# A change to a kernel

A Trainium2 kernel in raw Bass. Each change is traced through the code before it is run; then its result is given, and at the end why.

## The inputs

From the reference program:

~~~python
D_MODEL = 1024
BATCH = 1
SEQ = 2048
DEPTH = 2
DEC_BATCH = 1
DEC_SEQ = 32
PAST_LEN = 1024
CHUNK = 64
N_HEADS = 16
HEAD_DIM = 64
N_KV_HEADS = 4
GQA_GROUP = N_HEADS // N_KV_HEADS
ATTN_WIDTH = N_HEADS * HEAD_DIM
KV_WIDTH = N_KV_HEADS * HEAD_DIM
WINDOW = 128
WINDOW_CHUNKS = WINDOW // CHUNK
POOL_WIDTH = D_MODEL
POOL_WINDOWS = (2, 4, 8, 16)
N_POOL_GROUPS = len(POOL_WINDOWS)
POOL_GROUP_WIDTH = POOL_WIDTH // N_POOL_GROUPS
POOL_HIST = max(POOL_WINDOWS) - 1
N_POOL_LAYERS = (DEPTH + 1) // 2
N_ATTN_LAYERS = DEPTH // 2
NORM_EPS = 1e-6
MASK_VALUE = -1e30
kernel_name = "chunk_streaming_pool_swa_hybrid_step"
_drawn_inputs = setup_inputs
def setup_inputs(seed: int = 0) -> dict:
    key = jax.random.key(seed)
    ks = jax.random.split(key, 18)
    nrm = jax.random.normal
    f32 = jnp.float32
    return {
        "x_prompt": nrm(ks[0], (BATCH, SEQ, D_MODEL), f32),
        "x_sample": nrm(ks[1], (DEC_BATCH, DEC_SEQ, D_MODEL), f32),
        "c_prompt": nrm(ks[2], (BATCH, D_MODEL), f32),
        "c_sample": nrm(ks[3], (DEC_BATCH, D_MODEL), f32),
        "cache_pool": nrm(ks[4], (N_POOL_LAYERS, DEC_BATCH, POOL_HIST, POOL_WIDTH), f32),
        "cache_k": nrm(ks[5], (N_ATTN_LAYERS, DEC_BATCH, min(WINDOW, PAST_LEN), N_KV_HEADS, HEAD_DIM), f32),
        "cache_v": nrm(ks[6], (N_ATTN_LAYERS, DEC_BATCH, min(WINDOW, PAST_LEN), N_KV_HEADS, HEAD_DIM), f32),
        "norm_g": 1.0 + 0.1 * nrm(ks[7], (DEPTH, D_MODEL), f32),
        "ada_w": 0.5 * D_MODEL ** -0.5 * nrm(ks[8], (DEPTH, D_MODEL, 3 * D_MODEL), f32),
        "ada_b": 0.02 * nrm(ks[9], (DEPTH, 3 * D_MODEL), f32),
        "pool_w_in": D_MODEL ** -0.5 * nrm(ks[10], (N_POOL_LAYERS, D_MODEL, 2 * POOL_WIDTH), f32),
        "pool_w_grp": POOL_GROUP_WIDTH ** -0.5 * nrm(ks[11], (N_POOL_LAYERS, N_POOL_GROUPS, POOL_GROUP_WIDTH, POOL_GROUP_WIDTH), f32),
        "pool_scale": 1.0 + 0.1 * nrm(ks[12], (N_POOL_LAYERS, POOL_WIDTH), f32),
        "pool_w_out": POOL_WIDTH ** -0.5 * nrm(ks[13], (N_POOL_LAYERS, POOL_WIDTH, D_MODEL), f32),
        "attn_w_in": D_MODEL ** -0.5 * nrm(ks[14], (N_ATTN_LAYERS, D_MODEL, 2 * ATTN_WIDTH + 2 * KV_WIDTH), f32),
        "attn_sinks": nrm(ks[15], (N_ATTN_LAYERS, N_HEADS), f32),
        "attn_w_out": ATTN_WIDTH ** -0.5 * nrm(ks[16], (N_ATTN_LAYERS, ATTN_WIDTH, D_MODEL), f32),
        "final_g": 1.0 + 0.1 * nrm(ks[17], (D_MODEL,), f32),
    }
def setup_inputs(seed=0):
    import zlib
    import numpy as np
    out = dict(_drawn_inputs(seed))
    spreads = {}
    factors = {'cache_pool': 2.731, 'pool_scale': 3.215, 'attn_sinks': 8.0}
    for name, (base, spread) in spreads.items():
        noise = np.random.default_rng([zlib.crc32(name.encode()), seed]).standard_normal(out[name].shape)
        drawn = base * np.exp(spread * noise) if base else spread * noise
        out[name] = __import__('jax').numpy.asarray(drawn.astype(out[name].dtype))
    for name, factor in factors.items():
        out[name] = (out[name] * factor).astype(out[name].dtype)
    return out
~~~

## The kernel

This version passes the check below. Parts that the changes do not touch are left out, as marked.

~~~python
from contextlib import ExitStack
import concourse.bass as bass
from concourse import mybir
F32 = mybir.dt.float32
F32R = mybir.dt.float32r
I32 = mybir.dt.int32
ALU = mybir.AluOpType
ACT = mybir.ActivationFunctionType
AX_X = mybir.AxisListType.X
P = 128
D_MODEL = 1024
KT = D_MODEL // P
SEQ = 2048
PART = 512
PARTS = SEQ // PART
SAMPLE = 32
COLS = PART + SAMPLE
TILES = PART // P
GROUPS = 4
WINDOWS = (2, 4, 8, 16)
HIST = 16
HEADS = 16
HEAD_DIM = 64
WINDOW = 128
EPS = 1e-6
BIG = 1e33
RING = 4
AHEAD = 2
LANDING = 8
CHUNKS = 3
FORE = 2
EARLY = 24
SHIFT = 2
LOWEST = -3e38
U_PROMPT = 2 * HIST
U_SAMPLE = U_PROMPT + PART + 2 * HIST
U_COLS = U_SAMPLE + SAMPLE
S_COLS = HIST + PART + HIST + SAMPLE
K_CACHE = WINDOW + PART
K_NEW = K_CACHE + WINDOW
K_COLS = K_NEW + SAMPLE
R_ADA_B, R_NORM, R_FINAL, R_POOL, R_C, R_ALL = 0, 48, 64, 72, 80, 96
def slope(h):
    return 2.0 ** (-8.0 * (h + 1) / HEADS)
def spans(c0, w):
    out = []
    if c0 < PART:
        out.append((c0, min(w, PART - c0), 0))
    if c0 + w > PART:
        s = max(c0, PART)
        out.append((s, c0 + w - s, 1))
    return out
class Schedule:
    def __init__(self):
        self.tiles, self.units, self.items, self.steps = [], [], [], []
        self.first_unit, self.last_unit = {}, {}
        self.mods = [(0, 1), (0, 0), (0, 2), (1, 1), (1, 0), (1, 2)]
        self.first = 2 * KT
# ... lines 59 to 75 left out
        self.slot, self.before, held, at = [], [], {}, 0
# ... lines 77 to 89 left out
        for st in steps:
# ... lines 91 to 100 left out
    def split_to(self, j):
        while self.splits <= j:
            self.steps.append(("W", self.splits))
            self.splits += 1
    def tile(self, name):
        self.tiles.append(name)
        return len(self.tiles) - 1
    def group(self, p, j, kind, **more):
        return [self.unit(p, j, kind, b, **more) for b in range(len(self.blocks(p)))]
    def unit(self, p, j, kind, b, **more):
        c0, w = self.blocks(p)[b]
        u = len(self.units)
        if kind == "out" and more["layer"] and len(self.opened) in self.extra_banks(p):
            bank = len(self.opened)
        else:
            bank = self.rotation
            self.rotation = (self.rotation + 1) % 3
        if kind == "out" and more["layer"]:
            self.opened.append(u)
        self.units.append(dict(u=u, s=self.stage, p=p, j=j, kind=kind, b=b, c0=c0, w=w, bank=bank, prev=self.last_in.get(bank), **more))
        self.last_in[bank] = u
        self.first_unit.setdefault(j, u)
        self.last_unit[j] = u
        return u
    def project(self, u, k_from=0, k_to=KT, split=None):
        self.steps.append(("U", u, k_from, k_to))
        if k_to == KT and self.units[u]["b"] == 0:
            self.split_to((self.units[u]["j"] if split is None else split) + AHEAD)
    def ada(self, count=1):
        for _ in range(count):
            i = self.ada_next
            self.ada_next += 1
            self.steps.append(("ADA", i))
            if i % KT == KT - 1:
                self.steps.append(("MR", i // KT))
    def early(self, p, n):
        if p:
            i = EARLY // 3 * (p - 1) + n
            self.steps.append(("FW", i))
    def early_out(self, p, n):
        if p:
            self.steps.append(("FS", EARLY // 3 * (p - 1) + n))
    def early_next(self, p, n):
        i = EARLY // 3 * (p - 1) + n + FORE
        if p and i < EARLY:
            self.steps.append(("FL", i))
    def extra_banks(self, p):
        return (3,) if p else (3, 4)
    def blocks(self, p):
        return [(0, COLS // 2), (COLS // 2, COLS // 2)] if p == 0 else [(0, PART)]
    def out_rows(self, p):
        return ([TILES] if p == 0 else []) + list(range(TILES))
    def pool(self, p):
        s = self.steps
        n_tok = TILES + (p == 0)
        opened = []
        if p == 0:
            self.ada(KT)
            for t in range(n_tok):
                s.extend([("XT", 0, t), ("XS", 0, t)])
                if t == 1:
                    s.append(("MT", 0))
            s.extend([("HS", 0, k) for k in range(4)])
            self.split_to(0)
            s.extend([("HS", 0, k) for k in range(4, KT)])
            self.split_to(1)
            s.append(("NA", 0, 0))
            tiles = [self.tile(("pin", i)) for i in range(2)]
            late = [self.unit(0, tiles[i], "u", 1, n=i, g=0, i=i) for i in range(2)]
            for i in range(2):
                s.append(("U", late[i], 0, KT))
                if i == 0:
                    s.append(("NB", 0))
                self.ada(KT // 2)
            s.extend([("MT", 1), ("SH", 0), ("HC",)])
            opened = [[self.unit(0, tiles[i], "u", 0, n=i, g=0, i=i)] for i in range(2)]
        def emit(us):
            for u in us:
                self.project(u)
                if opened and u == opened[0][0]:
                    s.extend([("E1", x) for x in late])
                if p and self.units[u]["n"] == 0:
                    s.append(("NA", p - 1, 1))
                s.append(("E1", u))
# ... lines 185 to 187 left out
        for g in range(GROUPS):
            for i in range(2):
                emit(opened[i] if g == 0 and opened else self.group(p, self.tile(("pin", 2 * g + i)), "u", n=2 * g + i, g=g, i=i))
                if i == 0:
                    self.early(p, 2 * g)
                else:
                    self.early_out(p, 2 * g)
                if g < 2 and i:
                    self.ada(2)
                if i == 1:
                    s.append(("PL", p, g, 0))
            late, lower = [], []
            for i in range(2):
                us = self.group(p, self.tile(("pin", KT + 2 * g + i)), "gate", n=KT + 2 * g + i, g=g, i=i)
# ... lines 202 to 210 left out
                if i == 0:
                    self.early_next(p, 2 * g)
                    self.early(p, 2 * g + 1)
                    s.extend(late + [("PQ", p, g, 1)])
                    late = []
                    if g < 2:
                        self.ada(2)
                    elif g == 3:
                        s.append(("MT", 2 + p))
                        if p == 2:
                            s.append(("SH", 1))
            j = self.tile(("grp", g))
# ... lines 223 to 232 left out
        behind = {}
# ... lines 234 to 243 left out
    def next_attention(self, p):
        heads = [("HS", PARTS + p, k) for k in range(KT)]
        return [[("XA", p)]], {3: heads[:2], 4: heads[2:4], 5: heads[4:6] + [("DG", p)], 6: heads[6:] + [("NB", PARTS + p)]}
    def out_units(self, name, layer, p, plan, behind):
        s = self.steps
        order, made = [], []
        def finish(u, k_from=0):
            self.project(u, k_from)
            s.append(("E1", u))
            if layer == 0 and self.units[u]["b"] == len(self.blocks(p)) - 1:
                if made:
                    s.append(("XM", p, made[-1]))
                made.append(self.units[u]["n"])
        top = 3 + len(self.extra_banks(p)) if layer else 3
        for n in range(KT):
            j = self.tile((name, n))
            us = self.group(p, j, "out", n=n, layer=layer)
            fresh = us if len(order) >= top else us[top - len(order):] if len(order) + len(us) > top else []
            before = len(order)
            order.extend(us)
            if before < top <= len(order):
                done = [0] * top
                for x in plan:
                    if isinstance(x, list):
                        s.extend(x)
                        continue
                    i, k0, k1 = x
                    s.append(("U", order[i], k0, k1))
                    done[i] = k1
                    if i == 0 and k0 == 0:
                        self.split_to(self.units[order[0]]["j"] + 3)
                for i in range(top):
                    finish(order[i], done[i])
                    if layer == 0:
                        self.split_to(j + AHEAD)
            for u in fresh:
                finish(u)
            s.extend(behind.get(n, []))
        if layer == 0:
            s.append(("XM", p, KT - 1))
    def attention(self, p):
# ... lines 285 to 287 left out
        queue, to_norm = [None, None, None], []
# ... lines 289 to 292 left out
        def item(g, hp, tiles):
            a = len(self.items)
            self.items.append(dict(a=a, p=p, g=g, hp=hp, tiles=tiles, sample=tiles == (4,)))
            return a
        def slot(a, evacs=(), before=(), after=()):
            first, second = [e for e in evacs if e[0] == "E1"], [e for e in evacs if e[0] == "E2"]
            out = list(before)
            if a is not None:
                if self.items[a]["tiles"][0] == 0 and (self.items[a]["g"], self.items[a]["hp"]) != (0, 0):
                    out.append(("BI", p, self.items[a]["g"], self.items[a]["hp"]))
                out.append(("S", a))
            c, b = queue[0], queue[1]
            out += [("PV", c)] if c is not None else []
            out += first + to_norm + second
            out += [("OG", c)] if c is not None else []
            out += [("TR", b), ("PH", b)] if b is not None else []
            out += [("SM", a)] if a is not None else []
            out += [("YH", c)] if c is not None else []
            out += [("EX", a)] if a is not None else []
            out += [("PLO", b)] if b is not None else []
            out += [("YL", c)] if c is not None else []
            to_norm[:] = [("SR", a)] if a is not None else []
            out += list(after)
            queue.append(a)
            queue.pop(0)
            return out
# ... lines 319 to 324 left out
        for g in range(GROUPS):
            n = 2 * KT + 5 * g
            for what, tile, kind, ks, more in (
# ... lines 328 to 334 left out
                us = self.group(p, self.tile(tile), kind, **more)
                for b, u in enumerate(us):
                    self.project(u)
                    at = places.get((what, b))
                    a = new[at] if at is not None and new else None
                    before = [("VT", p, g)] if (what, b) == (("q0", 0) if p else ("q1", 0)) else []
                    s.extend(slot(a, [(e, u) for e in ks], before, [("KS", p, g)] if what == "kv" and u == us[-1] else []))
                    if leave:
                        s.extend(leave.pop(0))
        tail = [new[at] for (what, b), at in places.items() if what in ("kv", "q0")]
        drain = [slot(a) for a in tail + [None, None, None]]
        plan = [(0, 0, 6), drain[0], (1, 0, 6), drain[1], (2, 0, 6), drain[2], (3, 0, 6)]
        if p == 0:
            plan += [drain[3], (4, 0, 6)]
        plan += [(0, 6, 7), drain[-1], (1, 6, 7), (2, 6, 7), (3, 6, 7)]
        behind = {}
        if p + 1 < PARTS:
            begin, behind = self.next_attention(p + 1)
            plan = begin + plan
        self.out_units("aout", 1, p, plan, behind)
        if p + 1 == PARTS:
            s.append(("NA", p, 2))
            for t in self.out_rows(p):
                s.append(("FT", p, t))
            for t in self.out_rows(p):
                s.append(("FO", p, t))
def trunk_kernel(nc, I, O):
    sched = Schedule()
    tiles, units, items, steps = sched.tiles, sched.units, sched.items, sched.steps
    with ExitStack() as ctx:
        def sb(name, shape, dt=F32):
            return ctx.enter_context(nc.sbuf_tensor(name, shape, dt))
        def ps(name, shape):
            return ctx.enter_context(nc.psum_tensor(name, shape, F32))
        def sem(name):
            return ctx.enter_context(nc.semaphore(name))
        x_even, x_odd = sb("x_even", [P, KT, COLS]), sb("x_odd", [P, KT, PART])
        h_all_hi = sb("h_all_hi", [P, KT, SHIFT + COLS], F32R)
        h_all_lo = sb("h_all_lo", [P, KT, SHIFT + COLS], F32R)
        with nc.sbuf_tensor("opening", [P, LANDING, 1024], F32) as opening:
# ... lines 375 to 377 left out
        with nc.sbuf_tensor("w_raw", [P, RING, KT * P], F32) as w_raw:
# ... lines 379 to 383 left out
        with nc.sbuf_tensor("chunks", [P, CHUNKS, 1024], F32) as chunks:
            with nc.sbuf_tensor("fore_raw", [P, FORE, 1024], F32) as fore_raw, nc.sbuf_tensor("fore_hi", [P, FORE, 1024], F32R) as fore_hi:
# ... lines 386 to 393 left out
        acc = sb("acc", [P, COLS])
        sq = sb("sq", [P, COLS])
# ... lines 396 to 401 left out
        ident, ones = sb("ident", [P, P]), sb("ones", [P, P])
# ... lines 403 to 413 left out
        ss, var, rstd, power = sb("ss", [P, 5]), sb("var", [P, 5]), sb("rstd", [P, 5]), sb("power", [P, 5])
# ... lines 415 to 431 left out
        ps_u = [ps(f"ps_u{i}", [P, 512]) for i in range(3)]
        ps_s, ps_t, ps_o = ps("ps_s", [P, 2, 512]), ps("ps_t", [P, 2, 512]), ps("ps_o", [P, 512])
        s_flat = ps_s[:, :, :].rearrange("p a b -> p (a b)")
        t_flat = ps_t[:, :, :].rearrange("p a b -> p (a b)")
# ... lines 436 to 449 left out
        prm_turned, prm_ready, c_tanh, c_ready, mod_ready = (
            sem("prm_turned"), sem("prm_ready"), sem("c_tanh"), sem("c_ready"), sem("mod_ready"))
# ... lines 452 to 460 left out
        x_new, sq_ready, acc_ready, x_scaled = sem("x_new"), sem("sq_ready"), sem("acc_ready"), sem("x_scaled")
# ... lines 462 to 473 left out
        out_turned, out_act, out_dve = sem("out_turned"), sem("out_act"), sem("out_dve")
        nat_stored, cache_copied = sem("nat_stored"), sem("cache_copied")
        y_stored = [sem(f"y_stored{i}") for i in range(4)]
# ... lines 477 to 481 left out
        w_hi_dram = nc.dram_tensor("w_hi_kept", (len(kept), P, KT * P), F32, kind="Internal").ap()
        w_lo_dram = nc.dram_tensor("w_lo_kept", (len(kept), P, KT * P), F32, kind="Internal").ap()
        x_mid = nc.dram_tensor("x_mid", (PARTS, P, KT, COLS), F32, kind="Internal").ap()
        def own(j):
            return home[j] == j and j not in fore
        def splits(j):
            return sum(1 for i in kept if i <= j and own(i))
        def keeps(j):
            return sum(1 for i in kept if i <= j and slot_of[i] == slot_of[j] and own(i))
        def fore_done(eng):
            for i in range(FORE):
                eng.wait_ge(fore_kept[i], 32 * sum(1 for n in range(EARLY) if n % FORE == i))
            eng.wait_ge(ada_done, KT * len(sched.mods))
        def fetches(j):
            return sum(1 for i in range(j + 1) if slot_of[i] == slot_of[j] and not own(i))
        def tile_used(eng, j):
            eng.wait_ge(unit_done, sched.last_unit[j] + 1)
        first = sched.first
        mod_at = {m: i + 1 for i, m in enumerate(sched.mods)}
        def ada_slot(i):
            return (i % LANDING, i // LANDING + 1) if i < first else (LANDING + (i - first) % CHUNKS, (i - first) // CHUNKS + 1)
# ... lines 503 to 506 left out
        def bank_of(u):
            return ps_u[u["bank"]][:, shifts(u):512] if u["bank"] < 3 else ps_s[:, u["bank"] - 3, :]
        def shifts(u):
            return SHIFT if u["p"] == 0 and u["b"] == 0 and u["kind"] in ("u", "gate", "kv", "q", "agate") else 0
# ... lines 511 to 515 left out
        width = [2 * 2 * P if t[0] == "grp" else KT * P for t in tiles]
        def x_of(p):
            return x_odd if p % 2 else x_even
        def x_halves(p, t):
            if p:
                return ("act", "dve")
            return ("act", "act") if t % 2 == 0 else ("dve", "dve")
# ... lines 523 to 527 left out
        ft_at = {s[1:]: n for n, s in enumerate(ft)}
        ft_nth = {s[1:]: sched.out_rows(s[1]).index(s[2]) for s in ft}
        ft_act = {s[1:]: sum(1 for r in ft[:n + 1] if ft_nth[r[1:]] % 2 == 0) for n, s in enumerate(ft)}
        ft_dve = {s[1:]: sum(1 for r in ft[:n + 1] if ft_nth[r[1:]] % 2 == 1) for n, s in enumerate(ft)}
        def ft_bank(p, t):
            return "s" if ft_nth[(p, t)] == 0 or (p == PARTS - 1 and ft_nth[(p, t)] % 2 == 0) else "t"
        nat_order = [("state", 0), ("state", PARTS - 1)] + [("kv", 0, g) for g in range(GROUPS)] \
            + [("kv", PARTS - 1, g) for g in range(GROUPS)]
        out_unit = {}
# ... lines 537 to 540 left out
        def nat_free(eng, key):
            before = sum(nat_size[k] for k in nat_order[:nat_order.index(key)])
            if before:
                eng.wait_ge(nat_stored, before)
        def rows_stored(eng, i, n):
            count = len([m for m in range(n) if m % 4 == i])
            if count:
                eng.wait_ge(y_stored[i], 16 * count)
        norm_order = [s[1:] for s in steps if s[0] == "NA"]
        def norms(p, r):
            return norm_order.index((p, r)) + 1
        def summed(p, r):
            return p + 1 if r == 1 else PARTS + p + 1
        def x_row(p, t):
            if p:
                return work[:, t % 2, :]
            return silu_flat if t == TILES else x_in[:, t, :]
        def x_landed(eng, p, t):
            if p:
                eng.wait_ge(x_loaded[t % 2], 16 * (2 * (p - 1) + t // 2 + 1))
            else:
                eng.wait_ge(x_first[t], 16)
        def part_stored(eng, p):
            for i in range(4):
                rows_stored(eng, i, ft_at[(p, TILES - 1)] + 1)
        def out_row(p, t):
            if t == TILES:
                return silu_g[:, :, :].rearrange("p a c -> p (a c)")[:, 0:D_MODEL].rearrange("p (k c) -> p k c", k=KT)
            return x_of(p)[:, :, t * P:(t + 1) * P]
        def z_buf(u):
            return sq if u["m"] else acc
        def cols(p):
            return COLS if p == 0 else PART
        def tok_span(t):
            return (COLS - P, P - SAMPLE) if t == TILES else (t * P, 0)
        def x_banks(p, t):
            return (ps_t[:, 0, :], ps_t[:, 1, :]) if t % 2 else (ps_s[:, 0, :], ps_s[:, 1, :])
        def item_blocks(it):
            out = []
            for n, t in enumerate(it["tiles"]):
                for e in range(2):
                    out.append((2 * n + e, t, e, WINDOW if (it["p"] == 0 and t == 0) else 0))
            return out
        def score_block(it, at, k0):
            c = at // 2 * 256
            return ps_s[:, at % 2, c:c + WINDOW + SAMPLE] if it["sample"] else ps_s[:, at % 2, c + k0:c + 256]
        def span_of(it):
            if it["sample"]:
                return 0, 4 * SAMPLE
            return (256 if (it["p"] == 0 and it["tiles"][0] == 0) else 0), 1024
# ... lines 591 to 596 left out
        def _(sp):
            def load_raw(t, slot, s):
                dst = slot.rearrange("p (k n) -> p k n", k=KT)
                if t[0] == "pin":
# ... lines 601 to 615 left out
            def load_tile(j):
                t = tiles[j]
                if before_in[j] is not None:
                    tile_used(sp, before_in[j])
                    if own(before_in[j]):
                        sp.wait_ge(w_kept[slot_of[j]], 32 * keeps(before_in[j]))
                load_raw(t, w_raw[:, slot_of[j], :], raw_loaded[slot_of[j]])
            def keep_tile(j):
                sp.wait_ge(w_hi_ready, splits(j))
                sp.wait_ge(w_lo_ready, splits(j))
                n, i = width[j], kept.index(j)
                sp.dma_start(w_hi_dram[i, :, 0:n], w_hi[:, slot_of[j], 0:n].bitcast(F32)).then_inc(w_kept[slot_of[j]], 16)
                sp.dma_start(w_lo_dram[i, :, 0:n], w_lo[:, slot_of[j], 0:n].bitcast(F32)).then_inc(w_kept[slot_of[j]], 16)
            def fetch_tile(j):
# ... lines 630 to 633 left out
                else:
                    tile_used(sp, before_in[j])
                    if own(before_in[j]):
                        sp.wait_ge(w_kept[slot], 32 * keeps(before_in[j]))
                if home[j] in fore:
                    f = fore.index(home[j])
                    sp.wait_ge(fore_kept[f % FORE], 32 * (f // FORE + 1))
                else:
                    sp.wait_ge(w_kept[slot_of[home[j]]], 32 * keeps(home[j]))
                sp.dma_start(tile_hi[slot][:, 0:n].bitcast(F32), w_hi_dram[i, :, 0:n]).then_inc(w_fetched[slot], 16)
                sp.dma_start(tile_lo[slot][:, 0:n].bitcast(F32), w_lo_dram[i, :, 0:n]).then_inc(w_fetched[slot], 16)
            def load_ada(i):
                l, what = sched.mods[i // KT]
                half, pair = divmod(i % KT, 4)
                slot, nth = ada_slot(i)
                if i >= first + CHUNKS:
                    sp.wait_ge(ada_done, i - CHUNKS + 1)
                elif LANDING <= i < first:
                    sp.wait_ge(ada_done, i - LANDING + 1)
                at = what * D_MODEL + half * 512
                sp.dma_start(landing[slot].rearrange("p (k n) -> p k n", k=2),
                             I["ada_w"][l].rearrange("(k p) n -> p k n", p=P)[:, 2 * pair:2 * pair + 2, at:at + 512]).then_inc(ada_loaded[slot], 16)
            for name, at in (("ada_b", R_ADA_B), ("norm_g", R_NORM), ("final_g", R_FINAL), ("pool_scale", R_POOL),
                             ("c_prompt", R_C), ("c_sample", R_C + KT)):
                a = I[name] if name != "final_g" else I[name].rearrange("(o n) -> o n", o=1)
                rows = a.rearrange("l (k p) -> (l k) p", p=P)
                sp.dma_start(prm_rows[at:at + rows.shape[0], :], rows).then_inc(prm_loaded, 16)
            for i in range(KT):
                load_ada(i)
            for t in range(TILES):
                sp.dma_start(x_row(0, t), I["x_prompt"][0, t * P:(t + 1) * P, :]).then_inc(x_first[t], 16)
            sp.dma_start(x_row(0, TILES)[P - SAMPLE:P, :], I["x_sample"][0]).then_inc(x_first[TILES], 16)
            for j in range(2):
                load_tile(j)
            for i in range(KT, first):
                load_ada(i)
            for j in range(2, RING):
# ... lines 671 to 679 left out
            for st in steps:
# ... lines 681 to 722 left out
                elif st[0] == "XL":
# ... lines 724 to 730 left out
                    r0 = p * PART + t * P
                    sp.dma_start(x_row(p, t), I["x_prompt"][0, r0:r0 + P, :]).then_inc(x_loaded[t % 2], 16)
                elif st[0] == "PS":
                    p = st[1]
# ... lines 735 to 747 left out
                elif st[0] == "FO":
                    _, p, t = st
                    n = ft_at[(p, t)]
                    if ft_nth[(p, t)] % 2 == 0:
                        sp.wait_ge(out_act, ft_act[(p, t)])
                    else:
                        sp.wait_ge(out_dve, ft_dve[(p, t)])
                    if t == TILES:
                        sp.dma_start(O[1][0].rearrange("r (k c) -> r k c", k=KT), out_row(p, t)[P - SAMPLE:P]).then_inc(y_stored[n % 4], 16)
                    else:
                        r0 = p * PART + t * P
                        sp.dma_start(O[0][0, r0:r0 + P, :].rearrange("r (k c) -> r k c", k=KT), out_row(p, t)).then_inc(y_stored[n % 4], 16)
            sp.wait_ge(cache_copied, 32)
            sp.wait_ge(nat_stored, sum(nat_size.values()))
            for i in range(4):
                rows_stored(sp, i, len(ft))
        @block.tensor
        def _(pe):
            free = {"s": [], "t": [], "o": []}
            def claim(bank, *readers):
                for s, v in free[bank]:
                    pe.wait_ge(s, v)
                free[bank] = list(readers)
            def split_product(out, pairs, first=True, final=True):
                n = 3 * len(pairs) + (not final)
                i = 0 if first else 1
                n += i
                for whi, wlo, xhi, xlo in pairs:
                    for w, x in ((whi, xhi), (whi, xlo), (wlo, xhi)):
                        last = nc.tensor.matmul(out, w, x, start=(i == 0), stop=(i == n - 1))
                        i += 1
                return last
            pe.wait_ge(prm_loaded, 6 * 16)
            pe.wait_ge(pool_const, 2)
            claim("t", (prm_ready, 1))
            nc.tensor.transpose(t_flat[:, 0:R_ALL], prm_rows[0:R_ALL, :], ident[0:R_ALL, 0:R_ALL]).then_inc(prm_turned, 1)
            pe.wait_ge(dve_const, 1)
            pe.wait_ge(c_ready, 1)
            for st in steps:
# ... lines 787 to 829 left out
                elif kind == "NA" and st[2] > 0:
                    _, p, r = st
                    claim("o", (var_ready, norms(p, r)))
                    pe.wait_ge(acc_ready, summed(p, r) * (KT - 1))
                    pe.wait_ge(sq_ready, summed(p, r) * KT)
                    for t in range(TILES + (p == 0)):
                        c0, _ = tok_span(t)
                        nc.tensor.matmul(ps_o[:, t:t + 1], acc[:, c0:c0 + P], ones[:, 0:1], start=True, stop=False)
                        last = nc.tensor.matmul(ps_o[:, t:t + 1], sq[:, c0:c0 + P], ones[:, 0:1], start=False, stop=True)
                    last.then_inc(ssum_done, 1)
                elif kind == "NB":
                    stage = st[1]
# ... lines 842 to 848 left out
                elif kind == "U":
# ... lines 850 to 856 left out
                    elif u["prev"] is not None:
# ... lines 858 to 866 left out
                        else:
                            pe.wait_ge(x_new, v["nth_out"])
                    if sched.first_unit[j] == u["u"] and k_from == 0 and own(j):
                        pe.wait_ge(w_hi_ready, splits(j))
# ... lines 871 to 994 left out
                                                            start=(i == 0), stop=(i == 2 * len(kts) - 1))
                                    i += 1
                    last.then_inc(pv_done, 1)
                elif kind == "FT":
                    _, p, t = st
                    n = ft_at[(p, t)]
                    claim(ft_bank(p, t), (out_act, ft_act[(p, t)]) if ft_nth[(p, t)] % 2 == 0 else (out_dve, ft_dve[(p, t)]))
                    bank = s_flat if ft_bank(p, t) == "s" else t_flat
                    pe.wait_ge(x_scaled, (p + 1) * KT)
                    c0, _ = tok_span(t)
                    for k in range(KT):
                        last = nc.tensor.transpose(bank[:, k * P:(k + 1) * P], x_of(p)[:, k, c0:c0 + P], ident[:, :])
                    last.then_inc(out_turned, 1)
        @block.vector
        def _(dve):
            n_chain = [0]
            def link(ins):
                n_chain[0] += 1
                ins.then_inc(dve_chain, 1)
                dve.wait_ge(dve_chain, n_chain[0])
            V = nc.vector
# ... lines 1016 to 1040 left out
            for st in steps:
# ... lines 1042 to 1292 left out
                elif kind == "OG":
# ... lines 1294 to 1300 left out
                    if a:
                        dve.wait_ge(yo_hi, a)
                        dve.wait_ge(yo_lo, a)
                    dve.wait_ge(ssum_done, PARTS + p)
                    tok, q = (PART, SAMPLE) if it["sample"] else (it["tiles"][0] * P, P)
                    nt = len(it["tiles"])
# ... lines 1307 to 1313 left out
                elif kind == "FO":
                    _, p, t = st
                    if ft_nth[(p, t)] % 2 == 1:
                        n = ft_at[(p, t)]
                        dve.wait_ge(out_turned, n + 1)
                        dve.wait_ge(rstd_ready, norms(p, 2))
                        if p == 0 and t == TILES - 1:
                            dve.wait_ge(out_turned, ft_at[(p, TILES)] + 1)
                        bank = s_flat if ft_bank(p, t) == "s" else t_flat
                        V.tensor_scalar(out_row(p, t), bank.rearrange("p (k c) -> p k c", k=KT), rstd[:, t:t + 1], None, ALU.mult).then_inc(out_dve, 1)
        @block.scalar
        def _(act):
            A = nc.scalar.activation
            act.wait_ge(prm_turned, 1)
            A(prm[:, :], t_flat[:, 0:R_ALL], ACT.Copy).then_inc(prm_ready, 1)
            act.wait_ge(prm_ready, 1)
            A(c_t[:, :], prm[:, R_C:R_C + 16], ACT.Tanh, scale=0.5).then_inc(c_tanh, 1)
            for st in steps:
                kind = st[0]
                if kind == "W":
                    j = st[1]
                    act.wait_ge(raw_loaded[slot_of[j]], loads[j])
                    A(w_hi[:, slot_of[j], 0:width[j]], w_raw[:, slot_of[j], 0:width[j]], ACT.Copy).then_inc(w_hi_ready, 1)
                elif kind == "FW":
                    i = st[1]
                    act.wait_ge(fore_loaded[i % FORE], sum(32 if tiles[fore[n]][0] == "kv" else 16 for n in range(i + 1) if n % FORE == i % FORE))
                    A(fore_hi[:, i % FORE, :], fore_raw[:, i % FORE, :], ACT.Copy).then_inc(fore_hi_ready, 1)
                elif kind == "MR":
                    m = st[1]
                    act.wait_ge(ada_done, KT * (m + 1))
                    if m:
                        act.wait_ge(mod_turned, m)
                    A(mod_rows, mod_bank[m], ACT.Copy).then_inc(mod_rows_ready, 1)
                elif kind == "XT":
                    _, p, t = st
# ... lines 1349 to 1534 left out
                elif kind == "PH":
# ... lines 1536 to 1540 left out
                    o, e = span_of(it)
                    A(pt_hi[:, o:e], t_flat[:, o:e], ACT.Copy).then_inc(pt_hi_ready, 1)
                elif kind == "OG":
                    it = items[st[1]]
# ... lines 1545 to 1547 left out
                    if a:
                        act.wait_ge(og_ready, a)
                    act.wait_ge(ssum_done, PARTS + p)
                    A(h_half[:, 0:n], ps_o[64:128, 0:n], ACT.Copy).then_inc(half_ready, 1)
                elif kind == "YH":
                    it = items[st[1]]
                    a, p = it["a"], it["p"]
                    act.wait_ge(og_ready, a + 1)
                    tok, q = (PART, SAMPLE) if it["sample"] else (it["tiles"][0] * P, P)
                    nt = len(it["tiles"])
                    A(y_hi[:, 2 * it["g"] + it["hp"], tok:tok + nt * q], og[:, 0:nt * q], ACT.Copy).then_inc(yo_hi, 1)
                elif kind == "FO":
                    _, p, t = st
                    if ft_nth[(p, t)] % 2 == 0:
                        n = ft_at[(p, t)]
                        act.wait_ge(out_turned, n + 1)
                        act.wait_ge(rstd_ready, norms(p, 2))
                        if t == TILES:
                            act.wait_ge(og_ready, sum(1 for x in items if x["p"] == 0))
                        elif p == 0 and t == TILES - 1:
                            act.wait_ge(out_turned, ft_at[(p, TILES)] + 1)
                        bank = s_flat if ft_bank(p, t) == "s" else t_flat
                        A(out_row(p, t), bank.rearrange("p (k c) -> p k c", k=KT), ACT.Copy, scale=rstd[:, t:t + 1]).then_inc(out_act, 1)
        @block.gpsimd
        def _(pool):
            G = nc.gpsimd
            G.memset(ident[:, :], 0.0).then_inc(pool_const, 1)
            pool.wait_ge(pool_const, 1)
            G.affine_select(out=ident[:, :], in_=ident[:, :], compare_op=ALU.not_equal, fill=1.0, base=0,
# ... lines 1577 to 1580 left out
            for st in steps:
# ... lines 1582 to 1589 left out
                elif kind == "FW":
                    i = st[1]
                    pool.wait_ge(fore_hi_ready, i + 1)
                    pool.wait_ge(fore_loaded[i % FORE], sum(32 if tiles[fore[n]][0] == "kv" else 16 for n in range(i + 1) if n % FORE == i % FORE))
                    raw = fore_raw[:, i % FORE, :]
                    G.tensor_tensor(raw.bitcast(F32R), raw, fore_hi[:, i % FORE, :].bitcast(F32), ALU.subtract).then_inc(fore_lo_ready, 1)
# ... lines 1596 to 1637 left out
                    tok, q = (PART, SAMPLE) if it["sample"] else (it["tiles"][0] * P, P)
# ... lines 1639 to 1666 left out
_INS = ['x_prompt', 'x_sample', 'c_prompt', 'c_sample', 'cache_pool', 'cache_k', 'cache_v', 'norm_g', 'ada_w', 'ada_b',
        'pool_w_in', 'pool_w_grp', 'pool_scale', 'pool_w_out', 'attn_w_in', 'attn_sinks', 'attn_w_out', 'final_g']
_KV = (1, 1, WINDOW, 4, HEAD_DIM)
_OUTS = [(1, SEQ, D_MODEL), (1, SAMPLE, D_MODEL), (1, 1, HIST - 1, D_MODEL), _KV, _KV, (1, 1, HIST - 1, D_MODEL), _KV, _KV]
def kernel(**inputs):
# ... lines 1672 to 1676 left out
    for name in _INS:
        a = _np.ascontiguousarray(inputs[name])
        arrays[f"in_{name}_dram"] = a
        ins[name] = nc.dram_tensor(f"in_{name}_dram", a.shape, mybir.dt.from_np(a.dtype), kind="ExternalInput").ap()
    outs = [nc.dram_tensor(f"out_{i}_dram", shape, F32, kind="ExternalOutput").ap() for i, shape in enumerate(_OUTS)]
# ... lines 1682 to 1685 left out
~~~

## The check

Each version is built for the chip and then run in the instruction-level simulator with its race detector on. The run must end, and the outputs must be finite and agree with the reference within bounds. A version can fail by a data race, a semaphore race, a deadlock, NaN or inf, wrong values, a read of memory that it has not written, or a refusal by the build. The simulator fills memory that was never written with NaN and refuses most reads of bytes that still belong to an earlier tile.

## Change 1, to the kernel above

~~~diff
--- before.py
+++ after.py
@@ -156,28 +156,28 @@
         opened = []
         if p == 0:
             self.ada(KT)
+            self.split_to(0)
             for t in range(n_tok):
-                s.extend([("XT", 0, t), ("XS", 0, t)])
+                s.append(("XT", 0, t))
                 if t == 1:
                     s.append(("MT", 0))
-            s.extend([("HS", 0, k) for k in range(4)])
-            self.split_to(0)
-            s.extend([("HS", 0, k) for k in range(4, KT)])
+            s.extend([("HS", 0, k) for k in range(KT)])
             self.split_to(1)
+            s.extend([("XS", 0, t) for t in range(n_tok)])
             s.append(("NA", 0, 0))
             tiles = [self.tile(("pin", i)) for i in range(2)]
             late = [self.unit(0, tiles[i], "u", 1, n=i, g=0, i=i) for i in range(2)]
             for i in range(2):
                 s.append(("U", late[i], 0, KT))
-                if i == 0:
-                    s.append(("NB", 0))
                 self.ada(KT // 2)
-            s.extend([("MT", 1), ("SH", 0), ("HC",)])
+            s.extend([("NB", 0), ("MT", 1), ("SH", 0)])
             opened = [[self.unit(0, tiles[i], "u", 0, n=i, g=0, i=i)] for i in range(2)]
         def emit(us):
             for u in us:
                 self.project(u)
                 if opened and u == opened[0][0]:
+                    s.append(("HC",))
+                    s.append(("HC",))
                     s.extend([("E1", x) for x in late])
                 if p and self.units[u]["n"] == 0:
                     s.append(("NA", p - 1, 1))
@@ -192,8 +192,10 @@
                     self.early(p, 2 * g)
                 else:
                     self.early_out(p, 2 * g)
-                if g < 2 and i:
-                    self.ada(2)
+                if g < 2:
+                    self.ada(1)
+                elif g == 2 and i:
+                    self.ada(1)
                 if i == 1:
                     s.append(("PL", p, g, 0))
             late, lower = [], []
@@ -213,9 +215,9 @@
                     self.early(p, 2 * g + 1)
                     s.extend(late + [("PQ", p, g, 1)])
                     late = []
-                    if g < 2:
-                        self.ada(2)
-                    elif g == 3:
+                    if g < 3:
+                        self.ada(1)
+                    else:
                         s.append(("MT", 2 + p))
                         if p == 2:
                             s.append(("SH", 1))
@@ -294,7 +296,7 @@
             a = len(self.items)
             self.items.append(dict(a=a, p=p, g=g, hp=hp, tiles=tiles, sample=tiles == (4,)))
             return a
-        def slot(a, evacs=(), before=(), after=()):
+        def slot(a, evacs=(), before=(), split=(), after=(), drained=False):
             first, second = [e for e in evacs if e[0] == "E1"], [e for e in evacs if e[0] == "E2"]
             out = list(before)
             if a is not None:
@@ -303,13 +305,18 @@
                 out.append(("S", a))
             c, b = queue[0], queue[1]
             out += [("PV", c)] if c is not None else []
-            out += first + to_norm + second
-            out += [("OG", c)] if c is not None else []
-            out += [("TR", b), ("PH", b)] if b is not None else []
-            out += [("SM", a)] if a is not None else []
-            out += [("YH", c)] if c is not None else []
-            out += [("EX", a)] if a is not None else []
-            out += [("PLO", b)] if b is not None else []
+            out += first + to_norm + second + list(split)
+            gate_out = [("OG", c)] if c is not None else []
+            high = [("YH", c)] if c is not None else []
+            low = [("PLO", b)] if b is not None else []
+            turn = [("TR", b), ("PH", b)] if b is not None else []
+            soft, ex = ([("SM", a)], [("EX", a)]) if a is not None else ([], [])
+            if drained:
+                out += gate_out + turn + low + soft + high + ex
+            elif a is not None and self.items[a]["sample"]:
+                out += turn + soft + gate_out + ex + high + low
+            else:
+                out += gate_out + turn + soft + high + ex + low
             out += [("YL", c)] if c is not None else []
             to_norm[:] = [("SR", a)] if a is not None else []
             out += list(after)
@@ -338,11 +345,16 @@
                     at = places.get((what, b))
                     a = new[at] if at is not None and new else None
                     before = [("VT", p, g)] if (what, b) == (("q0", 0) if p else ("q1", 0)) else []
-                    s.extend(slot(a, [(e, u) for e in ks], before, [("KS", p, g)] if what == "kv" and u == us[-1] else []))
+                    split, after = [], []
+                    if p == 0 and (what, b) == ("q0", 0):
+                        split = [("KS", p, g)]
+                    elif p and what == "kv":
+                        after = [("KS", p, g)]
+                    s.extend(slot(a, [(e, u) for e in ks], before, split, after))
                     if leave:
                         s.extend(leave.pop(0))
         tail = [new[at] for (what, b), at in places.items() if what in ("kv", "q0")]
-        drain = [slot(a) for a in tail + [None, None, None]]
+        drain = [slot(a, drained=p == 0) for a in tail + [None, None, None]]
         plan = [(0, 0, 6), drain[0], (1, 0, 6), drain[1], (2, 0, 6), drain[2], (3, 0, 6)]
         if p == 0:
             plan += [drain[3], (4, 0, 6)]
@@ -351,11 +363,12 @@
         if p + 1 < PARTS:
             begin, behind = self.next_attention(p + 1)
             plan = begin + plan
+        else:
+            behind = {KT - 2: [("FP", p, t, 0, KT - 2) for t in range(2)]}
         self.out_units("aout", 1, p, plan, behind)
         if p + 1 == PARTS:
-            s.append(("NA", p, 2))
-            for t in self.out_rows(p):
-                s.append(("FT", p, t))
+            s.extend([("FP", p, t, KT - 2, KT - 1) for t in range(2)] + [("FP", p, 2, 0, KT - 1), ("NA", p, 2)])
+            s.extend([("FT", p, t) for t in range(3)] + [("FP", p, 3, 0, KT // 2), ("FT", p, 3)])
             for t in self.out_rows(p):
                 s.append(("FO", p, t))
 def trunk_kernel(nc, I, O):
@@ -530,7 +543,24 @@
         ft_act = {s[1:]: sum(1 for r in ft[:n + 1] if ft_nth[r[1:]] % 2 == 0) for n, s in enumerate(ft)}
         ft_dve = {s[1:]: sum(1 for r in ft[:n + 1] if ft_nth[r[1:]] % 2 == 1) for n, s in enumerate(ft)}
         def ft_bank(p, t):
-            return "s" if ft_nth[(p, t)] == 0 or (p == PARTS - 1 and ft_nth[(p, t)] % 2 == 0) else "t"
+            return "s" if ft_nth[(p, t)] == 0 else "t"
+        def ft_from(p, t):
+            if p < PARTS - 1:
+                return 0
+            return KT // 2 if t == 3 else KT - 1
+        def ft_halves(p, t):
+            last = [ps_u[out_unit[(PARTS - 1, 1, n)]["bank"]][:, :] for n in range(KT - 3, KT)]
+            if p == PARTS - 1 and t == 2:
+                return last[0], last[1]
+            if p == PARTS - 1 and t == 3:
+                return last[2], ps_o[:, :]
+            both = ps_s if ft_bank(p, t) == "s" else ps_t
+            return both[:, 0, :], both[:, 1, :]
+        def ft_out(p, t):
+            out = out_row(p, t)
+            if p == PARTS - 1 and t >= 2:
+                return [(out[:, 4 * i:4 * i + 4, :], half.rearrange("p (k c) -> p k c", k=4)) for i, half in enumerate(ft_halves(p, t))]
+            return [(out, (s_flat if ft_bank(p, t) == "s" else t_flat).rearrange("p (k c) -> p k c", k=KT))]
         nat_order = [("state", 0), ("state", PARTS - 1)] + [("kv", 0, g) for g in range(GROUPS)] \
             + [("kv", PARTS - 1, g) for g in range(GROUPS)]
         out_unit = {}
@@ -566,7 +596,11 @@
         def out_row(p, t):
             if t == TILES:
                 return silu_g[:, :, :].rearrange("p a c -> p (a c)")[:, 0:D_MODEL].rearrange("p (k c) -> p k c", k=KT)
+            if p == PARTS - 1:
+                return last_row(t).rearrange("p (k c) -> p k c", k=KT)
             return x_of(p)[:, :, t * P:(t + 1) * P]
+        def last_row(t):
+            return x_even[:, :, :].rearrange("p k c -> p (k c)")[:, t * D_MODEL:(t + 1) * D_MODEL]
         def z_buf(u):
             return sq if u["m"] else acc
         def cols(p):
@@ -660,11 +694,11 @@
                 sp.dma_start(prm_rows[at:at + rows.shape[0], :], rows).then_inc(prm_loaded, 16)
             for i in range(KT):
                 load_ada(i)
+            load_tile(0)
             for t in range(TILES):
                 sp.dma_start(x_row(0, t), I["x_prompt"][0, t * P:(t + 1) * P, :]).then_inc(x_first[t], 16)
             sp.dma_start(x_row(0, TILES)[P - SAMPLE:P, :], I["x_sample"][0]).then_inc(x_first[TILES], 16)
-            for j in range(2):
-                load_tile(j)
+            load_tile(1)
             for i in range(KT, first):
                 load_ada(i)
             for j in range(2, RING):
@@ -756,6 +790,9 @@
                         sp.dma_start(O[1][0].rearrange("r (k c) -> r k c", k=KT), out_row(p, t)[P - SAMPLE:P]).then_inc(y_stored[n % 4], 16)
                     else:
                         r0 = p * PART + t * P
+                        if p == PARTS - 1:
+                            sp.dma_start(O[0][0, r0:r0 + P, :], last_row(t)).then_inc(y_stored[n % 4], 16)
+                            continue
                         sp.dma_start(O[0][0, r0:r0 + P, :].rearrange("r (k c) -> r k c", k=KT), out_row(p, t)).then_inc(y_stored[n % 4], 16)
             sp.wait_ge(cache_copied, 32)
             sp.wait_ge(nat_stored, sum(nat_size.values()))
@@ -831,11 +868,16 @@
                     _, p, r = st
                     claim("o", (var_ready, norms(p, r)))
                     pe.wait_ge(acc_ready, summed(p, r) * (KT - 1))
+                    ahead = p == PARTS - 1 and r == 2
+                    if ahead:
+                        for t in range(TILES):
+                            nc.tensor.matmul(ps_o[:, t:t + 1], acc[:, t * P:(t + 1) * P], ones[:, 0:1], start=(t == 0), stop=False)
                     pe.wait_ge(sq_ready, summed(p, r) * KT)
                     for t in range(TILES + (p == 0)):
                         c0, _ = tok_span(t)
-                        nc.tensor.matmul(ps_o[:, t:t + 1], acc[:, c0:c0 + P], ones[:, 0:1], start=True, stop=False)
-                        last = nc.tensor.matmul(ps_o[:, t:t + 1], sq[:, c0:c0 + P], ones[:, 0:1], start=False, stop=True)
+                        if not ahead:
+                            nc.tensor.matmul(ps_o[:, t:t + 1], acc[:, c0:c0 + P], ones[:, 0:1], start=True, stop=False)
+                        last = nc.tensor.matmul(ps_o[:, t:t + 1], sq[:, c0:c0 + P], ones[:, 0:1], start=False, stop=not ahead or t == TILES - 1)
                     last.then_inc(ssum_done, 1)
                 elif kind == "NB":
                     stage = st[1]
@@ -995,16 +1037,24 @@
                                                             start=(i == 0), stop=(i == 2 * len(kts) - 1))
                                     i += 1
                     last.then_inc(pv_done, 1)
-                elif kind == "FT":
-                    _, p, t = st
-                    n = ft_at[(p, t)]
-                    claim(ft_bank(p, t), (out_act, ft_act[(p, t)]) if ft_nth[(p, t)] % 2 == 0 else (out_dve, ft_dve[(p, t)]))
-                    bank = s_flat if ft_bank(p, t) == "s" else t_flat
-                    pe.wait_ge(x_scaled, (p + 1) * KT)
+                elif kind in ("FP", "FT"):
+                    p, t = st[1:3]
+                    k0, k1 = st[3:5] if kind == "FP" else (ft_from(p, t), KT)
+                    done = (out_act, ft_act[(p, t)]) if ft_nth[(p, t)] % 2 == 0 else (out_dve, ft_dve[(p, t)])
+                    if p == PARTS - 1 and t == 2 and k0 == 0:
+                        pe.wait_ge(x_new, out_unit[(p, 1, KT - 2)]["nth_out"])
+                    elif p == PARTS - 1 and t == 3 and k0 == 0:
+                        pe.wait_ge(x_new, out_unit[(p, 1, KT - 1)]["nth_out"])
+                    elif p == PARTS - 1 and t == 3:
+                        claim("o", done)
+                    elif k0 == 0:
+                        claim(ft_bank(p, t), done)
+                    pe.wait_ge(x_scaled, p * KT + k1)
                     c0, _ = tok_span(t)
-                    for k in range(KT):
-                        last = nc.tensor.transpose(bank[:, k * P:(k + 1) * P], x_of(p)[:, k, c0:c0 + P], ident[:, :])
-                    last.then_inc(out_turned, 1)
+                    for k in range(k0, k1):
+                        last = nc.tensor.transpose(ft_halves(p, t)[k // 4][:, k % 4 * P:(k % 4 + 1) * P], x_of(p)[:, k, c0:c0 + P], ident[:, :])
+                    if kind == "FT":
+                        last.then_inc(out_turned, 1)
         @block.vector
         def _(dve):
             n_chain = [0]
@@ -1319,8 +1369,11 @@
                         dve.wait_ge(rstd_ready, norms(p, 2))
                         if p == 0 and t == TILES - 1:
                             dve.wait_ge(out_turned, ft_at[(p, TILES)] + 1)
-                        bank = s_flat if ft_bank(p, t) == "s" else t_flat
-                        V.tensor_scalar(out_row(p, t), bank.rearrange("p (k c) -> p k c", k=KT), rstd[:, t:t + 1], None, ALU.mult).then_inc(out_dve, 1)
+                        if p == PARTS - 1:
+                            part_stored(dve, p - 1)
+                        for out, bank in ft_out(p, t):
+                            last = V.tensor_scalar(out, bank, rstd[:, t:t + 1], None, ALU.mult)
+                        last.then_inc(out_dve, 1)
         @block.scalar
         def _(act):
             A = nc.scalar.activation
@@ -1566,8 +1619,11 @@
                             act.wait_ge(og_ready, sum(1 for x in items if x["p"] == 0))
                         elif p == 0 and t == TILES - 1:
                             act.wait_ge(out_turned, ft_at[(p, TILES)] + 1)
-                        bank = s_flat if ft_bank(p, t) == "s" else t_flat
-                        A(out_row(p, t), bank.rearrange("p (k c) -> p k c", k=KT), ACT.Copy, scale=rstd[:, t:t + 1]).then_inc(out_act, 1)
+                        if p == PARTS - 1:
+                            part_stored(act, p - 1)
+                        for out, bank in ft_out(p, t):
+                            last = A(out, bank, ACT.Copy, scale=rstd[:, t:t + 1])
+                        last.then_inc(out_act, 1)
         @block.gpsimd
         def _(pool):
             G = nc.gpsimd
~~~

### Trace

1. Hunks in order.
 - `pool`, p = 0 opening: `split_to(0)` moves ahead of `XT`, `XS` moves behind `HS`, `NB` moves behind both late `U` steps. `("HC",)` leaves the opening list and is appended twice in `emit`.
 - - `pool`: `ada` counts and places change for g = 0..2.
 - `attention`: `slot` gains `split` and `drained`, reorders OG/TR/PH/SM/YH/EX/PLO, and moves `KS` for p = 0.
 - Tail: `FP` steps; `FT` is split.
 - `ft_bank`, `ft_from`, `ft_halves`, `ft_out`: `ps_s`, `ps_t`, three `ps_u` banks and `ps_o`.
 - `out_row`, `last_row`: the last part goes into `x_even`.
 - SP: `load_tile(0)` is earlier, and the final store reads `last_row`.
 - PE `NA`: the acc products run ahead.
 - PE `FP`/`FT`; DVE and ACT `FO` add `part_stored` and write through `ft_out`.

2. ADA counts. Before the group loop, 8 + 2·4 = 16. Old loop per part: g = 0, 1 gave 2 + 2 each, so 8. New: g = 0 and 1 give 1 + 1 + 1 each, and g = 2 gives 1 + 1, so 8. Over four parts, 16 + 32 = 48 = `KT * len(sched.mods)`. `("MT", 2)` at p = 0, g = 3 needs module 2, whose ADA indices are 16..23; index 23 is issued in g = 2's gate. At p = 3, module 5 ends at 47, again in g = 2. The counts close.

3. SP opening. `load_tile(0)` now precedes the prompt rows. `before_in[0]` should be None for the first tile in its slot, and `loads[j]` counts per slot. Old code also issued this load after eight ADA loads without a wait on `ada_done`, so no access to `opening` becomes newly unordered by the move. The slot's landing semaphore is per slot, so x loads cannot fill it. Closed.

4. Opening compute. Does `XS` after `HS` lose its source? `x_row(0, t)` is `x_in[:, t, :]` or `silu_flat`, loaded once. Later uses of those bytes are behind this point, but the aliases of `x_in` and the XS body are left out. `NB` follows `NA` still, and both late `E1` steps follow `NB`. Nothing printed contradicts this move.

5. HC. In `emit`, the guard `if opened and u == opened[0][0]` is true for exactly one unit, the b = 0 unit of n = 0. Its body has `s.append(("HC",))` and then the same line again. Every engine walks `steps`, so every HC body is traced twice, where it was traced once.
 Does the tuple carry an occurrence index? No: it is `("HC",)`, unlike `("SH", 0)` or `("FW", i)`. Any wait inside it must use a constant or a separate trace-time counter. The bodies are in left-out lines.

6. What would a second HC do? The surrounding steps treat the sample history as a one-time input: `cache_pool` has rows of width 1024, while u is laid out with channels on partitions, which needs a turn, likely through PSUM. A one-shot body has the shape printed for `prm`: PE transposes and increments, ACT does `act.wait_ge(prm_turned, 1)` and then reads the bank. With that shape twice, PE's second `claim` waits for the first copy. PE then rewrites the bank, while the reader's second wait for the value 1 is already met by the first increment. The second read of the bank is then ordered with nothing in the second write. The Trainium skill's page on PSUM says two engines on one bank and quadrant at once raise an error, so this would be a data race. Whether HC has this shape is not printed; if it is only an ordered copy, repetition is harmless.

7. Attention `slot`. The call passes `before, split, after` positionally in the new order, so `KS` lands where intended. For p = 0 `KS` follows the q0 b = 0 evacuations, after kv's. For p > 0 kv has one unit, so it stays once per group. For a drained slot PLO moves ahead of SM, and for the sample slot TR/SM precede OG. Each stage still follows its producer: S before SM before EX for a, TR before PH before PLO for b, PV before OG before YH before YL for c. No engine receives a consumer before its own producer. The bodies of S, TR and KS are left out.

8. Tail banks. For p = 3, `extra_banks` is `(3,)`; units n = 0, 1, 2 rotate through r, r+1, r+2, n = 3 takes bank 3, and n = 4..7 take r, r+1, r+2, r. So n = 5, 6, 7 are in three different `ps_u` banks, assuming `opened` is reset per part. Tile 2 uses the banks of n = 5 and 6 and waits `x_new` for n = 6. Tile 3 uses the bank of n = 7 and `ps_o`. Does FP for tile 0 overwrite `ps_s` while out unit 3 is read? `pe.wait_ge(x_scaled, p * KT + k1)` is 24 + 6 = 30, so k = 3 has been evacuated and scaled. That closes.

9. FP/FT ranges. Tiles 0 and 1: k 0..5, 6, then FT 7. Tile 2: 0..6, then 7. Tile 3: 0..3, then FT 4..7. Each block is written once. `ft` counts only `FT` steps, so `out_turned` still rises once per row. Tile 3's upper half does `claim("o", done)`, whose stored entry is `(var_ready, norms(3, 2))`, so the sums in `ps_o` were read first.

10. `NA` for r = 2. For p = 3 only t = 0 has `start=True`. The skill page on PSUM says this clears the bits of the whole bank over the quadrants written; the output covers 128 partitions. Columns 1..3 then overwrite with their first product, and the sq products add. The sums are right.

11. `last_row`. `x_even` has 8·544 = 4352 columns per partition and 4·1024 = 4096 are used. Part 2's rows are still leaving it; FT indices of p = 2 are 9..12. `part_stored(act, 2)` waits 64, 48, 48, 48 on `y_stored[0..3]`. Could store 13 fill `y_stored[1]` for DVE? It is issued only after ACT's own row, which already waited for 48 there. Ordered.

12. `FO` with two instructions increments on the second only. The skill calls ScalarE and VectorE strict FIFO queues. Outputs are disjoint fp32 in SBUF and inputs are fp32 PSUM, legal for both engines. The store waits on `out_act`/`out_dve` of the last one.

13. Weighing. The tail rewrite and the ADA redistribution close with numbers. What remains is the repeated `("HC",)`: no index, no matching count changed anywhere in the diff, and a purpose that needs one pass. The most likely effect is a second turn and read of a PSUM bank whose absolute wait is already satisfied, met very early in part 0. A semaphore race, or a harmless repeat, is the lesser possibility. The forecast is a data race, held with reserve because the HC bodies are left out.

Verdict before the run: it fails with a data race (chance of passing: 27 in 100).

### Result

The version failed with a data race.

~~~text
PsumBankConflict: PSUM bank conflict (core 0): DVE READ(ps_s) and the earlier PE WRITE(ps_s) both use PSUM bank 3, partitions 0-31, and nothing orders them: the earlier instruction is PE instruction #211 and engine DVE is only synchronized with PE instructions through #203.
Prior Instruction I-1762 :  PE Matmult out=[dt.float32@ps_s_set+112:[[1024, 128], [1, 15]]] in=[dt.float32@ident_set:[[128, 15], [1, 15]], dt.float32@silu_g_set+896:[[1088, 15], [1, 128]]] start_tensor_calc=True stop_tensor_calc=True is_transpose=True tile_size=(32, 128) tile_position=(0, 0)  update:S[prm_turned]++1
Current Instruction I-12715 : DVE TensorCopy wait:S[prm_turned]>=2 out=[dt.float32@u_cache_set+1:[[128, 128], [16, 8], [1, 15]]] in=[dt.float32@ps_s_set:[[1024, 128], [16, 8], [1, 15]]]  update:S[prm_ready]++1
~~~

## Trying a fix

Steps 5 and 6 found it. DVE's TensorCopy waits for `prm_turned` >= 2, which the first HC pass already met, so it reads `ps_s` unordered against PE instruction #211, the second pass's transpose; DVE is synchronized only through #203. The duplicated `("HC",)` line in `emit` set it off.

~~~diff
--- before.py
+++ after.py
@@ -177,5 +177,4 @@
                 self.project(u)
                 if opened and u == opened[0][0]:
-                    s.append(("HC",))
                     s.append(("HC",))
                     s.extend([("E1", x) for x in late])
~~~

With one `("HC",)` the history is turned once, as before the change, so the wait for `prm_turned` >= 2 again covers the only transposes into `ps_s`. HC keeps its new place after the first b = 0 projection and before the late `E1` steps. The remaining risk is a second fault hidden so far, in the moved opening, the attention slots or the tail's banks; the trace closed the printed counts of those, so it weighs little. Chance of passing: 88 in 100.

The patched version passed the check.

The run confirms that one `("HC",)` is enough: the patch cures the fault at its source, adds no wait and gives up nothing of the change, as HC keeps its new place in `emit`. The patched version was not run on a chip. No hunk of the change was tested alone. The try calls the history's transposes "the only transposes into `ps_s`", which is too wide: the printed `FT` step also turns tiles into `ps_s`. What it needs is that a single HC pass brings `prm_turned` to 2 and that the copy reads only what that pass wrote; the HC body is in left-out lines, so this rests on the message and on the run that passed.

## Why change 1 failed

A wait for a fixed count orders a reader only after the increments needed to reach that count. It fits a body that is run once; before the change the opening list held one `("HC",)`, so the parameter transpose and one history pass brought the semaphore to the count that the copy names. The need for order is in the message and on the Trainium skill's PSUM page: two engines on one bank and quadrant at once raise `PSUM_COLLISION`, and colliding reads mostly get wrong data, so an overlap on a chip could spoil the result (not run there).

The trace in hindsight. The forecast was right. Steps 5 and 6 decided it: the doubled `("HC",)` without an index, then a fixed wait already met. Step 6 rested on a guess about left-out lines, modelled on the `prm` code. Its "the reader's second wait for the value 1 is already met" has the wrong value for HC: the message shows a wait for 2, on DVE. Recounted and sound: 48 ADA steps, `x_scaled` 30, the banks of n = 5 to 7, and `y_stored` 64, 48, 48, 48. Steps 3, 4 and 7 partly rested on left-out bodies. The result settles that HC is not a harmless repeat. The patched version, with one HC, passed, so the reordered opening, slots and tail raised no failure there.

To carry over. When an edit emits a step tuple without an index more than once, check whether any wait behind it uses a fixed semaphore value. If the first pass already satisfies such a wait, the wait does not order the second pass's access after what the second pass writes, and an access that needs that order is sound only if something else gives it.
